# A change to a kernel

A Trainium2 kernel in Tile. Each change is traced through the code before it is run; then its result is given, and at the end why.

## The inputs

From the reference program:

~~~python
D_MODEL = 1024
BATCH = 1
SEQ = 256
DEPTH = 1
N_MEM = 256
EPS = 1e-6
FOX_HEADS = 8
FOX_HEAD_DIM = 64
FOX_WIDTH = FOX_HEADS * FOX_HEAD_DIM
Q_BLOCK = 128
GDN_HEADS = 4
GDN_HEAD_DIM = 128
GDN_WIDTH = GDN_HEADS * GDN_HEAD_DIM
CONV_WIDTH = 4
CHUNK = 64
MIX_WIDTH = FOX_WIDTH + GDN_WIDTH
IN_PROJ_SIZES = (FOX_WIDTH, FOX_WIDTH, FOX_WIDTH, FOX_HEADS,
                 GDN_WIDTH, GDN_WIDTH, GDN_WIDTH, GDN_WIDTH, GDN_HEADS, GDN_HEADS)
IN_PROJ_WIDTH = sum(IN_PROJ_SIZES)
SPLIT_POINTS = tuple(np.cumsum(IN_PROJ_SIZES)[:-1].tolist())
MEM_HEADS = 4
MEM_HEAD_DIM = D_MODEL // MEM_HEADS
D_FF = 2816
FFN_RESIDUAL_WEIGHT = 0.5
CONV_WIDTH_2 = D_MODEL
CONV_TAPS = 31
DIFF_HEADS = 8
DIFF_HEAD_DIM = 64
DIFF_V_DIM = 2 * DIFF_HEAD_DIM
QK_WIDTH = DIFF_HEADS * 2 * DIFF_HEAD_DIM
ATTN_WIDTH = DIFF_HEADS * DIFF_V_DIM
ROPE_THETA = 500000.0
ROPE_DIM = DIFF_HEAD_DIM // 4
IN_SIZES = (CONV_WIDTH_2, CONV_WIDTH_2, QK_WIDTH, QK_WIDTH, ATTN_WIDTH, D_MODEL, D_MODEL)
def setup_inputs(seed=0):
    out = dict(first_inputs(seed))
    for name, value in second_inputs(seed + 1).items():
        if name != "x":
            out[name + "_2"] = value
    return out
def setup_inputs(seed=0):
    import zlib
    import numpy as np
    out = dict(_drawn_inputs(seed))
    spreads = {}
    factors = {'ffn1_post_norm': 3.338,
     'gdn_out_norm': 3.304,
     'mix_post_norm': 2.901,
     'mem_pre_norm': 3.858,
     'mem_kv_norm': 2.733,
     'mem_post_norm': 3.343,
     'ffn2_pre_norm': 4.346,
     'ffn2_post_norm': 6.842,
     'norm1_g_2': 6.874,
     'conv_dw_b_2': 64.0,
     'conv_ln_g_2': 43.695,
     'conv_ln_b_2': 64.0,
     'b_pw2_2': 64.0,
     'q_norm_g_2': 8.0,
     'k_norm_g_2': 8.0,
     'lambda_q1_2': 64.0,
     'lambda_k1_2': 64.0,
     'lambda_q2_2': 8.0,
     'lambda_k2_2': 8.0,
     'subln_g_2': 39.775,
     'norm2_g_2': 6.784,
     'router_bias_2': 8.0}
    for name, (base, spread) in spreads.items():
        noise = np.random.default_rng([zlib.crc32(name.encode()), seed]).standard_normal(out[name].shape)
        drawn = base * np.exp(spread * noise) if base else spread * noise
        out[name] = __import__('jax').numpy.asarray(drawn.astype(out[name].dtype))
    for name, factor in factors.items():
        out[name] = (out[name] * factor).astype(out[name].dtype)
    return out
~~~

## The kernel

This version passes the check below. Parts that the changes do not touch are left out, as marked.

~~~python
import math
from contextlib import ExitStack
import concourse.bass as bass
from concourse import mybir
dt = mybir.dt
F32, F32R, I32 = dt.float32, dt.float32r, dt.int32
AF = mybir.ActivationFunctionType
ALU = mybir.AluOpType
AX = mybir.AxisListType
PSUM = bass.MemoryType.PSUM
P = 128
T = 256
D = 1024
# ... lines 14 to 26 stand in the diff
    import numpy as np
    c = np.zeros((P, CW), np.float32)
    def put(name, v):
        o, w = COFF[name]
        c[: v.shape[0], o : o + w] = v
    r, q = np.arange(P)[:, None], np.arange(P)[None, :]
    tri = r <= q
    same = r // 64 == q // 64
    put("ident", r == q)
    put("tri", tri)
    put("triblk", tri & same)
    put("blk1", same)
    put("gmask", np.where(tri & same, 0.0, NEG))
    put("lvl", np.concatenate(
        [(r // (2 * s) == q // (2 * s)) & (r % (2 * s) < s) & (q % (2 * s) >= s) for s in (1, 2, 4, 8, 16, 32)], 1))
    diag = np.where(r >= q, 0.0, NEG)
    put("fmask", np.concatenate([diag, 0 * diag, diag], 1))
    put("tris", r < q)
    put("iota1", np.broadcast_to(q + 1, (P, P)))
# ... lines 46 to 51 stand in the diff
    return np.power(500000.0, -np.arange(0, 16, 2) / 16.0).astype(np.float32)[None]
class Net:
    def __init__(self, tc, A, es):
# ... lines 55 to 61 stand in the diff
        self.ps = pool("ps", 8, space=PSUM)
        nc = self.nc
        self.ident = self.cst.tile([P, P], F32, name="ident")
        nc.sync.dma_start(self.ident, A["consts"][:, :P])
        self.mhalf = self.cst.tile([P, 64], F32, name="mhalf")
        nc.gpsimd.memset(self.mhalf, -0.5)
        self.ones = self.cst.tile([P, P], F32, name="ones")
        nc.gpsimd.memset(self.ones, 1.0)
        self.h = self.cst.tile([P, 2, D], F32, name="h")
    def c(self, name):
        o, w = COFF[name]
        return self.C[:, o - self.C0 : o - self.C0 + w]
    def load_consts(self, pool, first, last):
        self.C0 = COFF[first][0]
        n = sum(COFF[last]) - self.C0
        self.C = pool.tile([P, n], F32, name="C")
        self.nc.scalar.dma_start(self.C, self.A["consts"][:, self.C0 : self.C0 + n])
    def psum(self, name="ps"):
        return self.ps.tile([P, 512], F32, name=name, tag="ps")
    def rstd(self, ss, n, mean, out=None, mul=1.0):
        nc = self.nc
        w = ss.shape[-1]
        o = out if out is not None else self.act.tile([P, w], F32, name="rs", tag="rs", bufs=4)
        nc.gpsimd.tensor_scalar(o, ss, mean, EPS, ALU.mult, ALU.add)
        nc.gpsimd.tensor_tensor(o, o, self.mhalf[: o.shape[0], :w], ALU.pow)
# ... lines 87 to 89 left out
    def bcast(self, vec, n=D, tag="gB", bufs=2, eng=None):
        t = self.act.tile([P, n], F32, name=tag, tag=tag, bufs=bufs)
        (eng or self.nc.sync).dma_start(t, vec.broadcast_to([P, n]))
        return t
    def split(self, hi, lo, src):
        self.nc.scalar.copy(hi, src)
        self.nc.vector.tensor_sub(lo, src, hi.bitcast(F32))
    def transpose_split(self, src, hi, lo, t):
        nc = self.nc
        n = src.shape[-1] // P
        pt = self.psum("tp")
        for c in range(n):
            nc.tensor.transpose(pt[:, c * P : (c + 1) * P], src[:, c * P : (c + 1) * P], self.ident)
        pv = pt[:, : n * P].rearrange("p (c t) -> p c t", c=n)
        sl = slice(t * P, (t + 1) * P)
        self.split(hi[:, :, sl], lo[:, :, sl], pv)
    def xT(self, tag="xT", bufs=1, kc=8):
        hi = self.act.tile([P, kc, T], F32R, name=tag + "h", tag=tag + "h", bufs=bufs)
        lo = self.act.tile([P, kc, T], F32R, name=tag + "l", tag=tag + "l", bufs=bufs)
        return hi, lo
    def norm_T(self, src, gain, tag="xT"):
# ... lines 111 to 113 left out
        for t in range(2):
            for b in range(2):
                jk = self.act.tile([P, 512], F32, name="junk", tag="junk", bufs=1)
                nc.scalar.activation(jk, src[:, t, b * 512 : b * 512 + 512], AF.Square,
                                     accum_out=ss[:, t, b : b + 1])
        nc.vector.tensor_add(ss[:, :, 0], ss[:, :, 0], ss[:, :, 1])
        rs = self.rstd(ss[:, :, 0], D, 1.0 / D)
        hi, lo = self.xT(tag)
        for t in range(2):
            for b in range(2):
                xn = self.act.tile([P, 512], F32, name="xn", tag="xn", bufs=3)
                s = slice(b * 512, b * 512 + 512)
                nc.vector.scalar_tensor_tensor(xn, src[:, t, s], rs[:, t : t + 1], gB[:, s], ALU.mult, ALU.mult)
                self.transpose_split(xn, hi[:, 4 * b : 4 * b + 4], lo[:, 4 * b : 4 * b + 4], t)
        return hi, lo
    def post_norm(self, fps, gain, mul):
# ... lines 130 to 132 left out
        for t in range(2):
# ... lines 134 to 137 left out
            rs = self.rstd(ss[:, t, 0:1], D, 1.0 / D, mul=mul)
            for b in range(2):
                s = slice(b * 512, b * 512 + 512)
# ... lines 141 to 146 left out
        raw = self.wraw.tile([P, kc, n], F32, name="wraw", tag="wraw")
        nc.sync.dma_start(raw, ap.rearrange("(c p) n -> p c n", p=P))
        return self.wsplit(raw)
    def wsplit(self, raw):
        kc, n = raw.shape[1:]
        out = []
        st = min(kc, max(1, 1024 // n))
        for c in range(0, kc, st):
            hi = self.whi.tile([P, st, n], F32R, name="whi", tag="whi")
            lo = self.wlo.tile([P, st, n], F32R, name="wlo", tag="wlo")
            self.split(hi, lo, raw[:, c : c + st])
            out += [(hi[:, i], lo[:, i]) for i in range(st)]
        return out
# ... lines 160 to 172 left out
    def lin_wide(self, xT, W, last=True):
# ... lines 174 to 176 left out
        ps = [[self.psum("lw") for _ in range(2)] for _ in range(2)]
# ... lines 178 to 193 left out
    def ffn(self, n):
        nc, A = self.nc, self.A
        xT = self.norm_T(self.h, A[n + "_pre_norm"])
        wg, wu, wd = A[n + "_w_gate"][0], A[n + "_w_up"][0], A[n + "_w_down"][0]
        with self.tc.tile_pool(name="ffn", bufs=1) as pool:
            hh = pool.tile([P, DFF // P, T], F32R, name="hh")
            hl = pool.tile([P, DFF // P, T], F32R, name="hl")
# ... lines 201 to 231 left out
        pt = self.psum("tp")
# ... lines 233 to 237 left out
        return self.mp.tile([P, 4, P], F32, name=name, tag="w2", bufs=20)
    def mixer(self):
        nc, A, tc = self.nc, self.A, self.tc
        W = A["w_in"][0]
# ... lines 242 to 253 left out
    def gates(self, xT, W):
        nc, A, mp = self.nc, self.A, self.mp
# ... lines 256 to 260 left out
        wh = mp.tile([P, 8, 32], F32R, name="wsmh")
        wl = mp.tile([P, 8, 32], F32R, name="wsml")
        self.split(wh, wl, w)
        ps = self.psum("gt")
# ... lines 265 to 270 left out
        pt = self.psum("gtT")
# ... lines 272 to 309 left out
        tri, ones = self.c("tri"), self.ones
# ... lines 311 to 332 left out
        return dict(nF=nF, Fq=Fq, gl=gl, gcum=gcum, eg=eg, etail=etail, beta=beta)
    def gdn_inputs(self, xT, W, g):
        nc, A, mp = self.nc, self.A, self.mp
# ... lines 336 to 338 left out
        for gi, nm in enumerate(("k", "q", "v")):
# ... lines 340 to 351 left out
            for t in range(2):
# ... lines 353 to 355 left out
                pv = pt.rearrange("p (h d) -> p h d", h=4)
# ... lines 357 to 410 left out
    def gdn_decay(self, g, t, out):
        nc, mp = self.nc, self.mp
# ... lines 413 to 415 left out
        pg = self.psum("G")
        nc.tensor.matmul(pg, self.ones, gtri.rearrange("p h c -> p (h c)"), start=True, stop=True)
        pv = pg.rearrange("p (h c) -> p h c", h=4)
# ... lines 419 to 427 left out
        nc, mp = self.nc, self.mp
# ... lines 429 to 464 left out
        nc, mp = self.nc, self.mp
# ... lines 466 to 474 left out
        ps = [self.psum("fv") for _ in range(2)]
# ... lines 476 to 480 left out
    def fox(self, qkv, g, mT):
        nc, mp = self.nc, self.mp
        q, k, v = qkv
        fmask = self.c("fmask")
# ... lines 485 to 526 left out
    def gdn(self, g, tk, mT):
        nc, A, mp = self.nc, self.A, self.mp
# ... lines 529 to 531 left out
        S = None
        for t in range(2):
            TT = tk["TT", t]
            pu, pw = self.psum("u"), self.psum("w")
# ... lines 536 to 543 left out
            for hf in range(2):
# ... lines 545 to 548 left out
                else:
                    pv = self.psum("ws")
# ... lines 551 to 571 left out
                S = S2
# ... lines 573 to 583 left out
    def memory(self):
        nc, A, tc = self.nc, self.A, self.tc
        with tc.tile_pool(name="mem", bufs=1) as mp:
# ... lines 587 to 589 left out
            W = A["mem_w_kv"][0]
# ... lines 591 to 608 left out
            for h in range(4):
# ... lines 610 to 614 left out
                p = mp.tile([P, 2, T], F32, name="mp", tag="mp", bufs=2)
                mx = mp.tile([P, 2], F32, name="mmx", tag="mmx", bufs=2)
                sm = mp.tile([P, 2], F32, name="msm", tag="msm", bufs=2)
                pv = ps.rearrange("p (t k) -> p t k", t=2)
# ... lines 619 to 643 left out
        nc, A, tc = self.nc, self.A, self.tc
# ... lines 645 to 655 left out
                    w = self.wraw.tile([P, 2048], F32, name="wraw", tag="wraw")
# ... lines 657 to 675 left out
    def norm_mod_T(self, gain, i):
        nc, A = self.nc, self.A
        g = self.act.tile([8, P], F32, name="rowsT", tag="rowsT", bufs=2)
        nc.scalar.dma_start(g, gain.rearrange("o (c p) -> (o c) p", p=P))
        pt = self.psum("tp")
# ... lines 681 to 684 left out
        sh = self.modc[:, 8 * i : 8 * i + 8]
# ... lines 686 to 693 left out
        hi, lo = self.xT()
# ... lines 695 to 709 left out
    def block(self):
        nc, A, tc = self.nc, self.A, self.tc
        W = A["w_in_2"][0]
# ... lines 713 to 751 left out
        nc, A, mp = self.nc, self.A, self.mp
# ... lines 753 to 776 left out
    def conv_norm(self, y):
        nc, A, mp = self.nc, self.A, self.mp
# ... lines 779 to 786 left out
        pv = self.psum("var")
# ... lines 788 to 800 left out
        hi, lo = self.xT()
# ... lines 802 to 806 left out
    def rope_tables(self):
        nc, A, mp = self.nc, self.A, self.mp
        pi = mp.tile([P, 2], I32, name="posi")
# ... lines 810 to 832 left out
    def diff_proj(self, xT, W):
        nc, A, mp = self.nc, self.A, self.mp
        cs, sn = self.rope_tables()
        out = []
        for nm, c0, g, mul in (("q", 2048, "q_norm_g_2", 0.125), ("k", 3072, "k_norm_g_2", 1.0)):
# ... lines 838 to 841 left out
            for b in range(2):
                ps = [self.psum("dq") for _ in range(2)]
                self.lin_tok(xT, W, c0 + 512 * b, 512, ps)
                for t in range(2):
# ... lines 846 to 863 left out
                    for c in range(4):
                        nc.tensor.transpose(pt[:, c * P : (c + 1) * P],
                                            x[:, 2 * c : 2 * c + 2].rearrange("p g d -> p (g d)"), self.ident)
                    nc.scalar.copy(dT[:, 4 * b : 4 * b + 4, t * P : (t + 1) * P],
                                   pt.rearrange("p (c q) -> p c q", c=4))
            out.append(dT)
        v = mp.tile([P, 2, D], F32, name="dv")
        for b in range(2):
            ps = [self.psum("dv") for _ in range(2)]
            self.lin_tok(xT, W, 4096 + 512 * b, 512, ps)
# ... lines 874 to 876 left out
    def diff_attn(self, at, sg):
        nc, A, mp = self.nc, self.A, self.mp
        qT, kT, v = at
        lam = []
        for i in ("1", "2"):
            a = mp.tile([P, 64], F32, name="la" + i)
            b = mp.tile([P, 64], F32, name="lb" + i)
            nc.scalar.dma_start(a, A["lambda_q%s_2" % i].broadcast_to([P, 64]))
            nc.scalar.dma_start(b, A["lambda_k%s_2" % i].broadcast_to([P, 64]))
            e = mp.tile([P, 1], F32, name="le" + i)
            nc.vector.tensor_mul(a, a, b)
            nc.vector.tensor_reduce(e, a, AX.X, ALU.add)
            nc.scalar.activation(e, e, AF.Exp)
            lam.append(e)
# ... lines 891 to 894 left out
        nc.scalar.dma_start(gB, A["subln_g_2"].broadcast_to([P, P]))
        self.load_consts(mp, "fmask", "fmask")
        fm = self.C
        spans = ((0, 0, P), (1, P, 3 * P))
        for hg in range(2):
            po = [self.psum("do") for _ in range(2)]
            for j in range(4):
                h = hg * 4 + j
                s = mp.tile([P, 2, 3 * P], F32, name="ds", tag="ds", bufs=2)
                mx = mp.tile([P, 2, 2], F32, name="dmx", tag="dmx", bufs=2)
                sm = mp.tile([P, 2, 2], F32, name="dsm", tag="dsm", bufs=2)
                for m in range(2):
                    r = slice(64 * m, 64 * m + 64)
                    pS = self.psum("ds")
# ... lines 909 to 912 left out
                for t, a, e in spans:
                    nc.vector.tensor_reduce(mx[:, t], s[:, :, a:e], AX.X, ALU.max, negate=True)
# ... lines 915 to 925 left out
                for i in range(3):
                    nc.tensor.transpose(pp[:, i * P : (i + 1) * P], s[:, 0, i * P : (i + 1) * P], self.ident)
                aT = mp.tile([P, 3 * P], F32, name="daT", tag="daT", bufs=2)
                nc.scalar.copy(aT, pp[:, : 3 * P])
                vh = lambda t: v[:, t, h * P : (h + 1) * P]
                o = slice(j * P, (j + 1) * P)
# ... lines 932 to 934 left out
            for t in range(2):
# ... lines 936 to 939 left out
                nc.vector.tensor_reduce(ss, v4(jk), AX.X, ALU.add)
                rs = self.rstd(ss, P, 1.0 / P, mul=1.0 - LAMBDA_INIT)
                y = self.act.tile([P, 512], F32, name="xn", tag="xn", bufs=3)
                nc.vector.tensor_mul(v4(y), v4(po[t]), rs.unsqueeze(2).broadcast_to([P, 4, P]))
                nc.vector.tensor_mul(v4(y), v4(y), gB.unsqueeze(1).broadcast_to([P, 4, P]))
                d = sg[:, t, hg * 512 : (hg + 1) * 512]
                nc.vector.tensor_mul(d, d, y)
    def moe(self):
# ... lines 948 to 954 stand in the diff
            acc = self.shared(h2T)
            self.experts(h2t, U, acc)
            gB = self.mod_row(5)
            self.add_gated(acc, gB)
            self.overflow(h2t, U, gB)
    def moe_norm(self):
        nc, A, mp = self.nc, self.A, self.mp
        gB = self.bcast(A["norm2_g_2"])
        sB = self.mod_row(4)
        hB = mp.tile([P, 2048], F32, name="shB", tag="xeh", bufs=LB)[:, :D]
        nc.sync.dma_start(hB, self.modr[24:32, :].rearrange("c p -> (c p)").unsqueeze(0).broadcast_to([P, D]))
# ... lines 966 to 973 left out
        rs = self.rstd(ss[:, :, 0], D, 1.0 / D)
        hi, lo = self.xT()
        th = mp.tile([P, 2, D], F32R, name="h2h")
        tl = mp.tile([P, 2, D], F32R, name="h2l")
        for t in range(2):
            for b in range(2):
                s = slice(b * 512, b * 512 + 512)
                xn = self.act.tile([P, 512], F32, name="xn", tag="xn", bufs=3)
                nc.vector.scalar_tensor_tensor(xn, self.h[:, t, s], rs[:, t : t + 1], gB[:, s], ALU.mult, ALU.mult)
                nc.vector.tensor_add(xn, xn, hB[:, s])
                self.transpose_split(xn, hi[:, 4 * b : 4 * b + 4], lo[:, 4 * b : 4 * b + 4], t)
                self.split(th[:, t, s], tl[:, t, s], xn)
        return (hi, lo), (th, tl)
    def route(self, h2T):
        nc, A, mp = self.nc, self.A, self.mp
        xh, xl = h2T
        w = mp.tile([P, 8, 64], F32, name="wr")
        nc.scalar.dma_start(w, A["w_router_2"][0].rearrange("(c p) n -> p c n", p=P))
        wh = mp.tile([P, 8, 64], F32R, name="wrh")
        wl = mp.tile([P, 8, 64], F32R, name="wrl")
        self.split(wh, wl, w)
        ps = self.psum("rt")
        for k in range(8):
            nc.tensor.matmul(ps[:64, :T], wh[:, k], xh[:, k], start=k == 0, stop=False)
            nc.tensor.matmul(ps[:64, :T], wh[:, k], xl[:, k], start=False, stop=False)
            nc.tensor.matmul(ps[:64, :T], wl[:, k], xh[:, k], start=False, stop=k == 7)
        lg = mp.tile([64, T], F32, name="lg")
        nc.vector.tensor_copy(lg, ps[:64, :T])
        pt = self.psum("lgT")
        for t in range(2):
            nc.tensor.transpose(pt[:, t * 64 : t * 64 + 64], lg[:, t * P : (t + 1) * P], self.ident[:64, :64])
        mk = lambda n, w=64: mp.tile([P, 2, w], F32, name=n)
        bB = mp.tile([P, 64], F32, name="rbB")
        nc.scalar.dma_start(bB, A["router_bias_2"].broadcast_to([P, 64]))
        sc, ch = mk("scores"), mk("choice")
        nc.scalar.activation(sc, pt[:, : 2 * 64].rearrange("p (t e) -> p t e", t=2), AF.Sigmoid)
        nc.vector.tensor_add(ch, sc, bB.unsqueeze(1).broadcast_to([P, 2, 64]))
# ... lines 1011 to 1014 left out
        gs = mk("gs", 8)
        nc.vector.tensor_add(gs, m8[:, :, :, 0], m8[:, :, :, 1])
        c1 = mp.tile([P, 2, 8, 8], F32, name="rk1")
        c2 = mp.tile([P, 2, 8, 8], F32, name="rk2")
        gj = gs.unsqueeze(2).broadcast_to([P, 2, 8, 8])
        gi = gs.unsqueeze(3).broadcast_to([P, 2, 8, 8])
        nc.vector.tensor_tensor(c1, gj, gi, ALU.is_gt)
        nc.vector.tensor_tensor(c2, gj, gi, ALU.is_equal)
        low = self.c("low8").rearrange("p (i j) -> p i j", i=8).unsqueeze(1).broadcast_to([P, 2, 8, 8])
        nc.vector.tensor_mul(c2, c2, low)
        nc.vector.tensor_add(c1, c1, c2)
        gm = mk("gm", 8)
        nc.vector.tensor_reduce(gm, c1, AX.X, ALU.add)
        nc.vector.tensor_scalar(gm, gm, 3.5, None, ALU.is_lt)
        pen = mk("pen", 8)
        nc.vector.tensor_scalar(pen, gm, -1.0, -NEG, ALU.add, ALU.mult)
        g8 = lambda a: a.rearrange("p t (g e) -> p t g e", g=8)
        b8 = lambda a: a.unsqueeze(3).broadcast_to([P, 2, 8, 8])
        nc.vector.tensor_mul(g8(ch), g8(ch), b8(gm))
        nc.vector.tensor_add(g8(ch), g8(ch), b8(pen))
        v8, mr, sel = mk("v8", 8), mk("mr"), mk("sel")
# ... lines 1036 to 1038 left out
        nc.vector.tensor_tensor(sel, mr, ch, ALU.is_lt)
        gates, den = mk("gates"), mp.tile([P, 2], F32, name="den")
        nc.vector.tensor_mul(gates, sel, sc)
        nc.vector.tensor_reduce(den, gates, AX.X, ALU.add)
        nc.vector.reciprocal(den, den)
        for t in range(2):
            nc.vector.tensor_scalar(gates[:, t], gates[:, t], den[:, t : t + 1], 2.5, ALU.mult, ALU.mult)
        return sel, gates
# ... lines 1047 to 1053 stand in the diff
        nc.tensor.matmul(pp[:, 64:128], tris, sel[:, 1], start=False, stop=True)
        pc = self.psum("cnt")
        for t in range(2):
            nc.tensor.matmul(pc[:E, 0:1], sel[:, t], ones[:, 0:1], start=t == 0, stop=t == 1)
        pm = mp.tile([P, 2, E], F32, name="pm")
        nc.vector.scalar_tensor_tensor(pm, pp[:, 0:128].rearrange("p (t e) -> p t e", t=2), 1.0, sel,
                                       ALU.add, ALU.mult)
        pmT, gT = mp.tile([E, T], F32, name="pmT"), mp.tile([E, T], F32, name="gT")
        pt = self.psum("pmT")
# ... lines 1063 to 1122 stand in the diff
        self.lin_feat(h2T, A["w_sh_gu_2"][0], 0, ps)
        hh = mp.tile([P, 2, T], F32R, name="shh")
        hl = mp.tile([P, 2, T], F32R, name="shl")
        for m in range(2):
            s = self.act.tile([P, 512], F32, name="xn", tag="xn", bufs=3)[:, :T]
            nc.scalar.activation(s, ps[m][:, :T], AF.Silu)
            nc.vector.tensor_mul(s, s, ps[m + 2][:, :T])
            self.split(hh[:, m], hl[:, m], s)
        return self.lin_wide((hh, hl), A["w_sh_down_2"][0], last=False)
# ... lines 1132 to 1144 stand in the diff
            self.xi = 1 - self.xi
            tag = "xTh" if self.xi else "xTl"
            xe = [self.act.tile([P, 8, 256], F32, name="xe", tag=tag, bufs=1)[:, :, :n]]
        for c in range(0, 8, 2):
            ps = self.psum("gx")
            for i in range(2):
                f = slice((c + i) * P, (c + i + 1) * P)
                j = 0
                for t in range(2):
                    for h in (th, tl):
                        nc.tensor.matmul(ps[:, i * n : (i + 1) * n], h[:, t, f], G[:, t], start=j == 0, stop=j == 3)
                        j += 1
            pv = ps[:, : 2 * n].rearrange("p (i s) -> p i s", i=2)
            if L:
                self.split(xe[0][:, c : c + 2], xe[1][:, c : c + 2], pv)
            elif c % 4:
                nc.vector.tensor_copy(xe[0][:, c : c + 2], pv)
            else:
                nc.scalar.copy(xe[0][:, c : c + 2], pv)
# ... lines 1164 to 1177 stand in the diff
                nc.tensor.transpose(pt[:, b * T + t * P : b * T + (t + 1) * P],
                                    G[:, t, b * P : (b + 1) * P].bitcast(F32), self.ident)
# ... lines 1180 to 1223 stand in the diff
        for k in range(0, 8, 2):
            for i, (hi, lo) in enumerate(self.wsplit(w[k // 4][:, k % 4 : k % 4 + 2])):
                c = k + i
# ... lines 1227 to 1324 stand in the diff
                    nc.tensor.matmul(ps, g, yh, start=True, stop=False)
                    nc.tensor.matmul(ps, g, yl, start=False, stop=True)
                    s = slice(b * 512, b * 512 + 512)
# ... lines 1328 to 1333 stand in the diff
        for t in range(2):
            self.nc.sync.dma_start(o[:, t], self.h[:, t])
def _net(tc, A, stages):
    with ExitStack() as es:
        net = Net(tc, A, es)
        net.load_x()
# ... lines 1340 to 1360 left out
norm2_g_2 w_router_2 router_bias_2 w_exp_gu_2 w_exp_down_2 w_sh_gu_2 w_sh_down_2""".split()
_STAGES = ("ffn1", "mix", "mem", "ffn2", "blk", "moe")
def kernel(**inputs):
    import numpy as np
# ... lines 1365 to 1368 left out
    arrays, A = {}, {}
    for name in _NAMES:
        a = np.ascontiguousarray(inputs[name])
        arrays["in_" + name] = a
        A[name] = nc.dram_tensor("in_" + name, a.shape, dt.from_np(a.dtype), kind="ExternalInput").ap()
    for name, a in (("consts", _consts()), ("freqs", _freqs())):
        arrays["in_" + name] = a
        A[name] = nc.dram_tensor("in_" + name, a.shape, F32, kind="ExternalInput").ap()
    A["out"] = nc.dram_tensor("out_0", (1, T, D), F32, kind="ExternalOutput").ap()
# ... lines 1378 to 1381 left out
~~~

## The check

Each version is built for the chip and then run in the instruction-level simulator with its race detector on. The run must end, and the outputs must be finite and agree with the reference within bounds. A version can fail by a data race, a semaphore race, a deadlock, NaN or inf, wrong values, a read of memory that it has not written, or a refusal by the build. The simulator fills memory that was never written with NaN and refuses most reads of bytes that still belong to an earlier tile. Tile gives a tile its slot at its first write; tiles of one tag take their slots in the order in which the code first writes them, while other ready work may be reordered; a deadlock over slots is found when the kernel is built.

## Change 1, to the kernel above

~~~diff
--- before.py
+++ after.py
@@ -14,13 +14,15 @@
 EPS = 1e-6
 DFF = 2816
 NEG = -1e30
-NL, NS = 14, 40
-WX, LB = 0, 1
+NL, NS, NQ = 14, 10, 29
+Q0 = 4 * NL + 2 * (NS + NS % 2)
+NSUB = Q0 + 4 * ((NQ + 3) // 4)
+WX, LB = 1, 1
 LAMBDA_INIT = 0.8 - 0.6 * math.exp(0.0)
 TWO_PI = (6.28125, 0.0019350051879882812, 3.0199159819567533e-07)
 COFF, CW = {}, 0
 for _n, _w in (("ident", P), ("tri", P), ("triblk", P), ("blk1", P), ("gmask", P), ("lvl", 6 * P),
-               ("fmask", 3 * P), ("tris", P), ("iota1", P), ("low8", 64), ("ecol", 1)):
+               ("fmask", 3 * P), ("tris", P), ("iota1", P), ("low8", 64), ("ecol", 1), ("sel4", 4)):
     COFF[_n] = (CW, _w)
     CW += _w
 def _consts():
@@ -46,6 +48,7 @@
     i8, j8 = np.arange(64) // 8, np.arange(64) % 8
     put("low8", np.broadcast_to(j8 < i8, (P, 64)))
     put("ecol", np.arange(P)[:, None])
+    put("sel4", r // 32 == np.arange(4)[None])
     return c
 def _freqs():
     import numpy as np
@@ -55,7 +58,7 @@
         self.tc, self.nc, self.A, self.es = tc, tc.nc, A, es
         pool = lambda name, bufs, **k: es.enter_context(tc.tile_pool(name=name, bufs=bufs, **k))
         self.cst = pool("cst", 1)
-        self.wraw = pool("wraw", 6)
+        self.wraw = pool("wraw", 4)
         self.whi = pool("whi", 4)
         self.wlo = pool("wlo", 4)
         self.act = pool("act", 1)
@@ -948,7 +951,7 @@
         nc, A, tc = self.nc, self.A, self.tc
         with tc.tile_pool(name="moe", bufs=1) as mp:
             self.mp = mp
-            self.load_consts(mp, "tris", "ecol")
+            self.load_consts(mp, "tris", "sel4")
             h2T, h2t = self.moe_norm()
             sel, gates = self.route(h2T)
             U = self.units(sel, gates)
@@ -1047,7 +1050,7 @@
     def units(self, sel, gates):
         nc, mp = self.nc, self.mp
         tris, ones, jrow = self.c("tris"), self.ones, self.c("iota1")
-        E, NSUB = 64, 2 * NL + NS
+        E = 64
         pp = self.psum("pos")
         nc.tensor.matmul(pp[:, 0:64], tris, sel[:, 0], start=True, stop=True)
         nc.tensor.matmul(pp[:, 64:128], ones, sel[:, 0], start=True, stop=False)
@@ -1063,60 +1066,50 @@
         for t in range(2):
             nc.tensor.transpose(pt[:E, t * P : (t + 1) * P], pm[:, t], self.ident)
             nc.tensor.transpose(pt[:E, T + t * P : T + (t + 1) * P], gates[:, t], self.ident)
-        nc.vector.tensor_copy(pmT, pt[:E, :T])
+        nc.scalar.copy(pmT, pt[:E, :T])
         nc.scalar.copy(gT, pt[:E, T:])
         col = lambda n, w=1: mp.tile([E, w], F32, name=n)
-        c, n, a, rem = col("cnt"), col("nSL", 2), col("na"), col("rem")
+        c, n, rem = col("cnt"), col("nSLQ", 3), col("rem")
+        hS, nL, hQ = n[:, 0:1], n[:, 1:2], n[:, 2:3]
         nc.vector.tensor_copy(c, pc[:E, 0:1])
-        nc.vector.tensor_scalar(a, c, 192.5, None, ALU.is_gt)
-        nc.vector.scalar_tensor_tensor(n[:, 1:2], c, 64.5, a, ALU.is_gt, ALU.add)
-        nc.vector.scalar_tensor_tensor(rem, n[:, 1:2], -128.0, c, ALU.mult, ALU.add)
-        nc.vector.tensor_scalar(n[:, 0:1], rem, 0.5, None, ALU.is_gt)
+        nc.vector.tensor_scalar(nL, c, 192.5, None, ALU.is_gt)
+        nc.vector.scalar_tensor_tensor(nL, c, 64.5, nL, ALU.is_gt, ALU.add)
+        nc.vector.scalar_tensor_tensor(rem, nL, -128.0, c, ALU.mult, ALU.add)
+        nc.vector.tensor_scalar(hS, rem, 32.5, None, ALU.is_gt)
+        nc.vector.scalar_tensor_tensor(hQ, rem, 0.5, hS, ALU.is_gt, ALU.subtract)
         pi = self.psum("idx")
-        nc.tensor.matmul(pi[:E, 0:2], tris[:E, :E], n, start=True, stop=True)
-        nc.tensor.matmul(pi[:E, 2:4], ones[:E, :E], n, start=True, stop=True)
-        ix = col("ix", 4)
-        nc.vector.tensor_copy(ix, pi[:E, 0:4])
+        nc.tensor.matmul(pi[:E, 0:3], tris[:E, :E], n, start=True, stop=True)
+        nc.tensor.matmul(pi[:E, 3:6], ones[:E, :E], n, start=True, stop=True)
+        ix, ix1 = col("ix", 6), col("ix1", 3)
+        nc.vector.tensor_copy(ix, pi[:E, 0:6])
+        nc.vector.tensor_scalar(ix1, pi[:E, 0:3], 1.0, None, ALU.add)
         Sel, Off = col("Sel", NSUB), col("Off", NSUB)
+        nc.gpsimd.memset(Sel, 0.0)
+        nc.gpsimd.memset(Off, 0.0)
         d, g = col("ud", NL), col("ug", NL)
-        ix1 = col("ix1", 2)
-        nc.vector.tensor_scalar(ix1, ix[:, 0:2], 1.0, None, ALU.add)
         nc.vector.tensor_scalar(d, jrow[:E, :NL], ix1[:, 1:2], None, ALU.subtract)
-        nc.vector.tensor_scalar(g, d, n[:, 1:2], None, ALU.is_lt)
+        nc.vector.tensor_scalar(g, d, nL, None, ALU.is_lt)
         nc.vector.scalar_tensor_tensor(g, d, -0.5, g, ALU.is_gt, ALU.mult)
-        nc.vector.scalar_tensor_tensor(d, d, 128.0, g, ALU.mult, ALU.mult)
+        nc.vector.tensor_scalar(d, d, 128.0, None, ALU.mult)
+        for i in range(4):
+            nc.vector.tensor_copy(Sel[:, i : 4 * NL : 4], g)
+            nc.vector.tensor_scalar(Off[:, i : 4 * NL : 4], d, 32.0 * i, None, ALU.add)
+        n128 = col("n128")
+        nc.vector.tensor_scalar(n128, nL, 128.0, None, ALU.mult)
         for i in range(2):
-            nc.vector.tensor_copy(Sel[:, i : 2 * NL : 2], g)
-            nc.vector.scalar_tensor_tensor(Off[:, i : 2 * NL : 2], g, 64.0 * i, d, ALU.mult, ALU.add)
-        n128 = col("n128")
-        nc.vector.tensor_scalar(n128, n[:, 1:2], 128.0, None, ALU.mult)
-        nc.vector.tensor_scalar(Sel[:, 2 * NL :], jrow[:E, :NS], ix1[:, 0:1], n[:, 0:1], ALU.is_equal, ALU.mult)
-        nc.vector.tensor_scalar(Off[:, 2 * NL :], Sel[:, 2 * NL :], n128, None, ALU.mult)
+            o = slice(4 * NL + i, 4 * NL + 2 * NS, 2)
+            nc.vector.tensor_scalar(Sel[:, o], jrow[:E, :NS], ix1[:, 0:1], hS, ALU.is_equal, ALU.mult)
+            nc.vector.tensor_scalar(Off[:, o], Sel[:, o], n128, 32.0 * i, ALU.mult, ALU.add)
+        o = slice(Q0, Q0 + NQ)
+        nc.vector.tensor_scalar(Sel[:, o], jrow[:E, :NQ], ix1[:, 2:3], hQ, ALU.is_equal, ALU.mult)
+        nc.vector.tensor_scalar(Off[:, o], Sel[:, o], n128, None, ALU.mult)
+        nc.vector.tensor_mul(Off, Off, Sel)
         pid = self.psum("ids")
         nc.tensor.matmul(pid[:1, :NSUB], self.c("ecol")[:E], Sel, start=True, stop=True)
         ids = mp.tile([1, NSUB], I32, name="ids")
         nc.vector.tensor_copy(ids, pid[:1, :NSUB])
         Pu, gU = self.unit_cols(pmT, gT, Sel, Off, "s")
         return dict(ids=ids, Pu=Pu, gU=gU, pmT=pmT, gT=gT, n=n, ix=ix)
-    def unit_cols(self, pmT, gT, Sel, Off, tag):
-        nc, mp = self.nc, self.mp
-        E, n = Sel.shape
-        nOff = mp.tile([E, n], F32, name="nOff" + tag)
-        nc.vector.tensor_scalar(nOff, Off, -1.0, None, ALU.mult)
-        pu = self.psum("Pu")
-        pg = self.psum("gU")
-        for t in range(2):
-            s = slice(t * P, (t + 1) * P)
-            o = slice(t * n, (t + 1) * n)
-            nc.tensor.matmul(pu[:, o], pmT[:, s], Sel, start=True, stop=False)
-            nc.tensor.matmul(pu[:, o], self.ones[:E], nOff, start=False, stop=True)
-            nc.tensor.matmul(pg[:, o], gT[:, s], Sel, start=True, stop=True)
-        Pu = mp.tile([P, 2, n], F32, name="Pu" + tag)
-        nc.vector.tensor_copy(Pu, pu[:, : 2 * n].rearrange("p (t u) -> p t u", t=2))
-        gU = mp.tile([P, 2, n, 2], F32R, name="gU" + tag)
-        pv = pg[:, : 2 * n].rearrange("p (t u) -> p t u", t=2)
-        self.split(gU[:, :, :, 0], gU[:, :, :, 1], pv)
-        return Pu, gU
     def shared(self, h2T):
         nc, A, mp = self.nc, self.A, self.mp
         ps = [self.psum("sh") for _ in range(4)]
@@ -1132,13 +1125,12 @@
     def slots(self, h2t, Pu, gU, u0, nb, L):
         nc, mp = self.nc, self.mp
         th, tl = h2t
-        ns, n = 2 * nb, 128 * nb
+        ns, n = 4 * nb, 128 * nb
         G = mp.tile([P, 2, 256], F32R, name="G", tag="G", bufs=2)[:, :, :n]
         nc.vector.tensor_tensor(
-            G.rearrange("p t (u s) -> p t u s", s=64),
-            self.c("iota1")[:, 0:64].unsqueeze(1).unsqueeze(1).broadcast_to([P, 2, ns, 64]),
-            Pu[:, :, u0 : u0 + ns].unsqueeze(3).broadcast_to([P, 2, ns, 64]), ALU.is_equal)
-        xe = []
+            G.rearrange("p t (u s) -> p t u s", s=32),
+            self.c("iota1")[:, 0:32].unsqueeze(1).unsqueeze(1).broadcast_to([P, 2, ns, 32]),
+            Pu[:, :, u0 : u0 + ns].unsqueeze(3).broadcast_to([P, 2, ns, 32]), ALU.is_equal)
         if L:
             xe = [mp.tile([P, 8, 256], F32R, name="xe" + i, tag="xe" + i, bufs=LB)[:, :, :n] for i in "hl"]
         else:
@@ -1164,14 +1156,14 @@
         pg = self.psum("gg")
         for b in range(nb):
             for t in range(2):
-                nc.tensor.matmul(pg[:, 4 * b : 4 * b + 4], G[:, t, b * P : (b + 1) * P],
-                                 gU[:, t, u0 + 2 * b : u0 + 2 * b + 2].rearrange("p u i -> p (u i)"),
+                nc.tensor.matmul(pg[:, 8 * b : 8 * b + 8], G[:, t, b * P : (b + 1) * P],
+                                 gU[:, t, u0 + 4 * b : u0 + 4 * b + 4].rearrange("p u i -> p (u i)"),
                                  start=t == 0, stop=t == 1)
         gs = mp.tile([P, 2], F32, name="gsl", tag="gsl", bufs=4)
-        pv = pg[:, : 4 * nb].rearrange("p (b u i) -> p b u i", b=nb, u=2)
-        for i in range(2):
-            r = slice(64 * i, 64 * i + 64)
-            nc.vector.tensor_reduce(gs[r, :nb], pv[r, :, i], AX.X, ALU.add)
+        gm = mp.tile([P, 2, 4, 2], F32, name="gslm", tag="gslm", bufs=2)
+        nc.vector.tensor_mul(gm[:, :nb], pg[:, : 8 * nb].rearrange("p (b u i) -> p b u i", b=nb, u=4),
+                             self.c("sel4").unsqueeze(1).unsqueeze(3).broadcast_to([P, nb, 4, 2]))
+        nc.vector.tensor_reduce(gs[:, :nb], gm[:, :nb].rearrange("p b u i -> p b (u i)"), AX.X, ALU.add)
         pt = self.psum("GT")
         for b in range(nb):
             for t in range(2):
@@ -1180,44 +1172,43 @@
         GT = mp.tile([P, 2, T], F32R, name="GT", tag="GT", bufs=4)
         nc.scalar.copy(GT[:, :nb], pt[:, : nb * T].rearrange("p (b t) -> p b t", b=nb))
         return xe, GT, gs
-    def expert_weights(self, ids, u):
+    def expert_weights(self, ids, us):
         nc, A, mp = self.nc, self.A, self.mp
-        e = nc.sync.value_load(ids[0:1, u : u + 1], min_val=0, max_val=63)
-        gu = A["w_exp_gu_2"][0][bass.ds(e, 1)].rearrange("o (c p) n -> p (o c) n", p=P)
-        dn = A["w_exp_down_2"][0][bass.ds(e, 1)].rearrange("o (c p) n -> p (o c) n", p=P)
-        out = []
+        es = [nc.sync.value_load(ids[0:1, u : u + 1], min_val=0, max_val=63) for u in us]
+        out = [[] for _ in us]
         for i in range(3):
-            self.wi += 1
-            own = WX > 0 and self.wi % 2
-            pool, k = (mp, dict(tag="wx", bufs=WX)) if own else (self.wraw, dict(tag="wraw"))
-            sh = [P, 4, 512] if i < 2 else [P, 2, D]
-            w = pool.tile(sh, F32, name="wraw", **k)
-            nc.sync.dma_start(w, gu[:, 4 * i : 4 * i + 4] if i < 2 else dn)
-            out.append(w)
+            for j, e in enumerate(es):
+                self.wi += 1
+                own = WX > 0 and self.wi % 2
+                pool, k = (mp, dict(tag="wx", bufs=WX)) if own else (self.wraw, dict(tag="wraw"))
+                w = pool.tile([P, 4, 512] if i < 2 else [P, 2, D], F32, name="wraw", **k)
+                W = A["w_exp_gu_2"] if i < 2 else A["w_exp_down_2"]
+                src = W[0][bass.ds(e, 1)].rearrange("o (c p) n -> p (o c) n", p=P)
+                nc.sync.dma_start(w, src[:, 4 * i : 4 * i + 4] if i < 2 else src)
+                out[j].append(w)
         return out
-    def glu(self, ps, gate):
+    def glu(self, ps, gate, r):
         nc, mp = self.nc, self.mp
         s = mp.tile([P, 256], F32, name="es", tag="es", bufs=3)
-        nc.scalar.activation(s, ps[:, :256], AF.Silu)
-        nc.vector.scalar_tensor_tensor(s, s, gate, ps[:, 256:], ALU.mult, ALU.mult)
+        nc.scalar.activation(s[:r], ps[:r, :256], AF.Silu)
+        nc.vector.scalar_tensor_tensor(s[:r], s[:r], gate[:r], ps[:r, 256:], ALU.mult, ALU.mult)
         pt = self.psum("ehT")
         for c in range(2):
-            nc.tensor.transpose(pt[:, c * P : (c + 1) * P], s[:, c * P : (c + 1) * P], self.ident)
-        return pt[:, :256].rearrange("p (c s) -> p c s", c=2)
-    def ysplit(self, y):
+            nc.tensor.transpose(pt[:, c * r : (c + 1) * r], s[:r, c * P : (c + 1) * P], self.ident[:r, :r])
+        return pt[:, : 2 * r].rearrange("p (c s) -> p c s", c=2)
+    def ysplit(self, y, r=P):
         yh = self.mp.tile([P, 512], F32R, name="yh", tag="yh", bufs=2)
         yl = self.mp.tile([P, 512], F32R, name="yl", tag="yl", bufs=2)
-        self.split(yh, yl, y)
-        return yh, yl
-    def scatter(self, y, GT, acc, last=False):
+        self.split(yh[:r], yl[:r], y[:r])
+        return yh[:r], yl[:r]
+    def scatter(self, y, b, GT, acc, last, r=P):
         nc = self.nc
-        for b in range(2):
-            yh, yl = self.ysplit(y[b])
-            for t in range(2):
-                g = GT[:, t * P : (t + 1) * P]
-                nc.tensor.matmul(acc[t][b], g, yh, start=False, stop=False)
-                nc.tensor.matmul(acc[t][b], g, yl, start=False, stop=last)
-    def unit_L(self, w, xe, GT, gate, acc, last=False):
+        yh, yl = self.ysplit(y, r)
+        for t in range(2):
+            g = GT[:r, t * P : (t + 1) * P]
+            nc.tensor.matmul(acc[t][b], g, yh, start=False, stop=False)
+            nc.tensor.matmul(acc[t][b], g, yl, start=False, stop=last)
+    def unit_L(self, w, xe, GT, gate, put):
         nc, mp = self.nc, self.mp
         xh, xl = xe
         ps = self.psum("eg")
@@ -1227,98 +1218,124 @@
                 nc.tensor.matmul(ps, xh[:, c], hi, start=c == 0, stop=False)
                 nc.tensor.matmul(ps, xh[:, c], lo, start=False, stop=False)
                 nc.tensor.matmul(ps, xl[:, c], hi, start=False, stop=c == 7)
-        pt = self.glu(ps, gate)
+        pt = self.glu(ps, gate, P)
         hh = mp.tile([P, 2, P], F32R, name="ehh", tag="ehh", bufs=2)
         hl = mp.tile([P, 2, P], F32R, name="ehl", tag="ehl", bufs=2)
         self.split(hh, hl, pt)
-        y = [self.psum("y") for _ in range(2)]
-        for c in range(2):
-            for hi, lo in self.wsplit(w[2][:, c : c + 1]):
-                for b in range(2):
-                    o = slice(b * 512, b * 512 + 512)
-                    nc.tensor.matmul(y[b], hh[:, c], hi[:, o], start=c == 0, stop=False)
-                    nc.tensor.matmul(y[b], hh[:, c], lo[:, o], start=False, stop=False)
-                    nc.tensor.matmul(y[b], hl[:, c], hi[:, o], start=False, stop=c == 1)
-        if acc is None:
-            return y
-        self.scatter(y, GT, acc, last)
-    def unit_S(self, wa, wb, xe, GT, gate, acc, last=False):
+        for b in range(2):
+            y = self.psum("y")
+            for c, (hi, lo) in enumerate(self.wsplit(w[2][:, :, b * 512 : b * 512 + 512])):
+                nc.tensor.matmul(y, hh[:, c], hi, start=c == 0, stop=False)
+                nc.tensor.matmul(y, hh[:, c], lo, start=False, stop=False)
+                nc.tensor.matmul(y, hl[:, c], hi, start=False, stop=c == 1)
+            put(b, y)
+    def unit_cols(self, pmT, gT, Sel, Off, tag):
         nc, mp = self.nc, self.mp
+        E, n = Sel.shape
+        nOff = mp.tile([E, n], F32, name="nOff" + tag)
+        nc.vector.tensor_scalar(nOff, Off, -1.0, None, ALU.mult)
+        pu = self.psum("Pu")
+        pg = self.psum("gU")
+        for t in range(2):
+            s = slice(t * P, (t + 1) * P)
+            o = slice(t * n, (t + 1) * n)
+            nc.tensor.matmul(pu[:, o], pmT[:, s], Sel, start=True, stop=False)
+            nc.tensor.matmul(pu[:, o], self.ones[:E], nOff, start=False, stop=True)
+            nc.tensor.matmul(pg[:, o], gT[:, s], Sel, start=True, stop=True)
+        Pu = mp.tile([P, 2, n], F32, name="Pu" + tag)
+        nc.vector.tensor_copy(Pu, pu[:, : 2 * n].rearrange("p (t u) -> p t u", t=2))
+        gU = mp.tile([P, 2, n, 2], F32R, name="gU" + tag)
+        pv = pg[:, : 2 * n].rearrange("p (t u) -> p t u", t=2)
+        self.split(gU[:, :, :, 0], gU[:, :, :, 1], pv)
+        return Pu, gU
+    def unit_multi(self, ws, n, xe, GT, gate, put):
+        nc, mp = self.nc, self.mp
+        r = n * len(ws)
         ps = self.psum("eg")
         for k in range(8):
-            for i, w in ((0, wa), (1, wb)):
-                r = slice(64 * i, 64 * i + 64)
-                nc.tensor.matmul(ps[r], xe[:, k, r], w[k // 4][:, k % 4], start=k == 0, stop=k == 7)
-        pt = self.glu(ps, gate)
+            for i, w in enumerate(ws):
+                o = slice(n * i, n * i + n)
+                nc.tensor.matmul(ps[o], xe[:, k, o], w[k // 4][:, k % 4], start=k == 0, stop=k == 7)
+        pt = self.glu(ps, gate, r)
         hT = mp.tile([P, 2, P], F32, name="ehT", tag="ehT", bufs=2)
-        nc.scalar.copy(hT, pt)
-        y = [self.psum("y") for _ in range(2)]
+        nc.scalar.copy(hT[:, :, :r], pt)
         for b in range(2):
+            y = self.psum("y")
             for c in range(2):
-                for i, w in ((0, wa), (1, wb)):
-                    r = slice(64 * i, 64 * i + 64)
-                    nc.tensor.matmul(y[b][r], hT[:, c, r], w[2][:, c, b * 512 : b * 512 + 512],
+                for i, w in enumerate(ws):
+                    o = slice(n * i, n * i + n)
+                    nc.tensor.matmul(y[o], hT[:, c, o], w[2][:, c, b * 512 : b * 512 + 512],
                                      start=c == 0, stop=c == 1)
-        self.scatter(y, GT, acc, last)
+            put(b, y)
     def experts(self, h2t, U, acc):
         ids, Pu, gU = U["ids"], U["Pu"], U["gU"]
         self.wi, self.xi = 0, 0
-        nS = NS // 2
-        seq = []
-        for i in range(max(NL, nS)):
-            seq += [("L", i)] * (i < NL) + [("S", i)] * (i < nS)
+        nS, nQ = (NS + 1) // 2, (NQ + 3) // 4
+        seq = [((i + 0.5) / NL, "L", i) for i in range(NL)]
+        seq += [((i + 0.4) / nS, "S", i) for i in range(nS)]
+        seq += [((i + 0.3) / nQ, "Q", i) for i in range(nQ)]
+        seq = [q[1:] for q in sorted(seq)]
+        first = dict(L=0, S=4 * NL, Q=Q0)
+        cnt = dict(L=NL, S=nS, Q=nQ)
         ready = {}
         for q, (kind, i) in enumerate(seq):
             last = q == len(seq) - 1
-            L = kind == "L"
-            u0 = 2 * i if L else 2 * NL + 2 * i
-            if i % 2 == 0:
-                nb = min(2, (NL if L else nS) - i)
-                ready[kind] = self.slots(h2t, Pu, gU, u0, nb, L)
+            nb = 2 if kind == "L" else 1
+            u0 = first[kind] + 4 * i
+            if i % nb == 0:
+                ready[kind] = self.slots(h2t, Pu, gU, u0, min(nb, cnt[kind] - i), kind == "L")
             xe, GT, gs = ready[kind]
-            j = i % 2
+            j = i % nb
             xj = [x[:, :, j * P : (j + 1) * P] for x in xe]
-            if L:
-                w = self.expert_weights(ids, u0)
-                self.unit_L(w, xj, GT[:, j], gs[:, j : j + 1], acc, last)
+            GTj, gate = GT[:, j], gs[:, j : j + 1]
+            if kind == "L":
+                w = self.expert_weights(ids, [u0])[0]
+                self.unit_L(w, xj, GTj, gate, lambda b, y: self.scatter(y, b, GTj, acc, last))
             else:
-                wa = self.expert_weights(ids, u0)
-                wb = self.expert_weights(ids, u0 + 1)
-                self.unit_S(wa, wb, xj[0], GT[:, j], gs[:, j : j + 1], acc, last)
+                n = 64 if kind == "S" else 32
+                k = min(NS - 2 * i, 2) if kind == "S" else min(NQ - 4 * i, 4)
+                ws = self.expert_weights(ids, [u0 + n // 32 * v for v in range(k)])
+                self.unit_multi(ws, n, xj[0], GTj, gate,
+                                lambda b, y: self.scatter(y, b, GTj, acc, last, n * k))
     def overflow(self, h2t, U, gB):
         nc, mp, tc = self.nc, self.mp, self.tc
         E = 64
         n, ix = U["n"], U["ix"]
         col = lambda nm, w=1: mp.tile([E, w], F32, name="ov" + nm)
-        cnt, nx, xs, ok, nxi = col("c"), col("n", 2), col("x", 3), col("k", 3), mp.tile([1, 1], I32, name="ovi")
+        cnt, nx, xs, ok, nxi = col("c"), col("n", 4), col("x", 4), col("k", 4), mp.tile([1, 1], I32, name="ovi")
         nc.vector.memset(cnt, 0.0)
-        nc.vector.tensor_scalar(nx[:, 0:1], ix[:, 2:3], -float(NS), 0.0, ALU.add, ALU.max)
-        nc.vector.tensor_scalar(nx[:, 1:2], ix[:, 3:4], -float(NL), 0.0, ALU.add, ALU.max)
-        nc.vector.tensor_add(nxi, nx[0:1, 0:1], nx[0:1, 1:2])
+        for i, cap in enumerate((NS, NL, NQ)):
+            nc.vector.tensor_scalar(nx[:, i : i + 1], ix[:, 3 + i : 4 + i], -float(cap), 0.0, ALU.add, ALU.max)
+        nc.vector.tensor_add(nx[:, 3:4], nx[:, 0:1], nx[:, 1:2])
+        nc.vector.tensor_add(nxi, nx[0:1, 2:3], nx[0:1, 3:4])
         nc.vector.tensor_scalar(xs[:, 0:1], ix[:, 0:1], -float(NS), nx[:, 1:2], ALU.add, ALU.add)
+        nc.vector.tensor_scalar(xs[:, 2:3], ix[:, 2:3], -float(NQ), nx[:, 3:4], ALU.add, ALU.add)
         for i in range(2):
-            nc.vector.tensor_scalar(xs[:, i + 1 : i + 2], ix[:, 1:2], i - float(NL), None, ALU.add)
-            nc.vector.tensor_scalar(ok[:, i + 1 : i + 2], n[:, 1:2], i + 0.5, None, ALU.is_gt)
+            o = slice(2 * i + 1, 2 * i + 2)
+            nc.vector.tensor_scalar(xs[:, o], ix[:, 1:2], i - float(NL), None, ALU.add)
+            nc.vector.tensor_scalar(ok[:, o], n[:, 1:2], i + 0.5, None, ALU.is_gt)
         nc.vector.tensor_scalar(ok[:, 0:1], ix[:, 0:1], NS - 0.5, n[:, 0:1], ALU.is_gt, ALU.mult)
+        nc.vector.tensor_scalar(ok[:, 2:3], ix[:, 2:3], NQ - 0.5, n[:, 2:3], ALU.is_gt, ALU.mult)
         total = nc.values_load(nxi[0:1, 0:1], min_val=0, max_val=96)
         with tc.For_i(0, total):
-            hit, sel, off = col("h", 3), col("s", 2), col("o", 2)
+            hit, sel, off = col("h", 4), col("s", 4), col("o", 4)
             nc.vector.scalar_tensor_tensor(hit, xs, cnt, ok, ALU.is_equal, ALU.mult)
             nc.vector.tensor_reduce(sel[:, 0:1], hit, AX.X, ALU.add)
-            nc.vector.tensor_copy(sel[:, 1:2], sel[:, 0:1])
-            nc.vector.scalar_tensor_tensor(off[:, 0:1], hit[:, 0:1], n[:, 1:2], hit[:, 2:3], ALU.mult, ALU.add)
+            nc.vector.tensor_copy(sel[:, 1:4], sel[:, 0:1].broadcast_to([E, 3]))
+            nc.vector.tensor_add(off[:, 0:1], hit[:, 0:1], hit[:, 2:3])
+            nc.vector.scalar_tensor_tensor(off[:, 0:1], off[:, 0:1], n[:, 1:2], hit[:, 3:4], ALU.mult, ALU.add)
             nc.vector.tensor_scalar(off[:, 0:1], off[:, 0:1], 128.0, None, ALU.mult)
-            nc.vector.scalar_tensor_tensor(off[:, 1:2], sel[:, 0:1], 64.0, off[:, 0:1], ALU.mult, ALU.add)
+            for i in range(1, 4):
+                nc.vector.scalar_tensor_tensor(off[:, i : i + 1], sel[:, 0:1], 32.0 * i, off[:, 0:1], ALU.mult, ALU.add)
             pid = self.psum("ids")
             nc.tensor.matmul(pid[:1, :1], self.c("ecol")[:E], sel[:, 0:1], start=True, stop=True)
             ids = mp.tile([1, 1], I32, name="oid")
             nc.vector.tensor_copy(ids, pid[:1, :1])
             Pu, gU = self.unit_cols(U["pmT"], U["gT"], sel, off, "o")
             xe, GT, gs = self.slots(h2t, Pu, gU, 0, 1, True)
-            w = self.expert_weights(ids, 0)
-            y = self.unit_L(w, xe, GT[:, 0], gs[:, 0:1], None)
-            for b in range(2):
-                yh, yl = self.ysplit(y[b])
+            w = self.expert_weights(ids, [0])[0]
+            def put(b, y):
+                yh, yl = self.ysplit(y)
                 for t in range(2):
                     ps = self.psum("ov")
                     g = GT[:, 0, t * P : (t + 1) * P]
@@ -1328,6 +1345,7 @@
                     v = self.act.tile([P, 512], F32, name="xn", tag="xn", bufs=3)
                     nc.vector.tensor_mul(v, ps, gB[:, s])
                     nc.vector.tensor_add(self.h[:, t, s], self.h[:, t, s], v)
+            self.unit_L(w, [x[:, :, :P] for x in xe], GT[:, 0], gs[:, 0:1], put)
             nc.vector.tensor_scalar(cnt, cnt, 1.0, None, ALU.add)
     def store(self):
         o = self.A["out"][0].rearrange("(t p) d -> p t d", p=P)
~~~

### Trace

1. The hunks, in order.
- Constants: NS 10, NQ 29, Q0 = 56 + 20 = 76, NSUB = 76 + 32 = 108; WX 0 to 1 turns on tag "wx".
- New constant "sel4", 4 columns, loaded by `load_consts(mp, "tris", "sel4")`.
- Pool "wraw": 6 slots to 4.
- `units`: three classes (S, L, Q); Sel/Off [64,108] memset on GpSimd, then strided writes; pmT copied by ScalarE.
- `unit_cols` moved, body unchanged.
- `slots`: 32-wide sub-slots, pg columns 8 per block, new tag "gslm".
- `expert_weights`: takes a list; allocates part-major across experts.
- `glu`, `ysplit`, `scatter`: row count r.
- `unit_L`, `unit_multi`: one PSUM y per b, callback `put`.
- `experts`: new sequence with Q units of up to 4 experts.
- `overflow`: four classes of hit, four sub-columns.

2. How many weight slots exist? `own = WX > 0 and self.wi % 2` sends odd wi to `dict(tag="wx", bufs=WX)`, one slot, and even wi to "wraw", four slots. Consecutive tiles alternate. Before the change WX = 0 and all tiles used six "wraw" slots; `unit_S` held at most wa and wb, six tiles.

3. The sequence. nS = 5, nQ = 8, NL = 14. Keys: L0 0.5/14 = 0.0357, Q0 0.3/8 = 0.0375, S0 0.4/5 = 0.08, L1 0.107. Order begins L0, Q0, S0, L1.

4. L0: does one "wx" slot suffice? wi = 1, 2, 3: w[0] in wx, w[1] in wraw, w[2] in wx. w[0] is read by `self.wsplit(w[k // 4][:, k % 4 : k % 4 + 2])` for k = 0, 2; after those splits it is released and w[2] takes the slot. w[2] is read only by `self.wsplit(w[2][:, :, b * 512 : ...])` later, and nothing that reads w[0] depends on it. The splits of w[0] do not need w[1] or w[2]. L0 resolves, serialised.

5. Q0: k = min(29 - 0, 4) = 4, n = 32, us = [76, 77, 78, 79]. The loops `for i in range(3): for j, e in enumerate(es): self.wi += 1` give:
- i=0: j0 wi=4 wraw, j1 wi=5 wx, j2 wi=6 wraw, j3 wi=7 wx.
- i=1: wi 8 to 11, same pattern; i=2: wi 12 to 15, same.
So ws[1][0] and ws[3][0] both carry tag "wx" with one slot, ws[1][0] written first.

6. When is ws[1][0] released? Its readers are `nc.tensor.matmul(ps[o], xe[:, k, o], w[k // 4][:, k % 4], start=k == 0, stop=k == 7)` for k = 0..3, i = 1. Traced order is (k0,i0), (k0,i1), (k0,i2), (k0,i3), (k1,i0), (k1,i1) and so on. (k0,i3) needs ws[3][0], whose DMA needs the slot of ws[1][0], which is freed only after (k3,i1).
Is (k1,i1) bound to follow (k0,i3)? They write partitions 96–127 and 32–63 of the same PSUM tile `ps`, one bank. Tile tracks dependencies per bank of a tensor, and two TensorE instructions on one bank keep queue order. The Trainium skill, "TensorE: Matmul & The Clock Gate", states that matmuls start and finish in program order; with the queue order of this one bank kept, a waiting (k0,i3) holds back the later matmuls into `ps`. With that order kept: DMA ws[3][0] waits on (k3,i1), which follows (k0,i3), which waits on DMA ws[3][0]. That is a cycle.
The remaining escape is a scheduler that treats the disjoint quadrants as independent and issues the i=1 chain ahead of i=3; step 7 tests it.

7. Would free reordering resolve it? "wx" write order: ws[1][0], ws[3][0], ws[1][1], ws[3][1], ws[1][2], ws[3][2]. The first four could run as i1 k0–3, i3 k0–3, i1 k4–7, i3 k4–7. Then ws[1][2] takes the slot. Its readers are `nc.tensor.matmul(y[o], hT[:, c, o], w[2][:, c, b * 512 : b * 512 + 512], ...)` for b = 0 and b = 1, with a separate `y = self.psum("y")` per b. ws[3][2] waits for the b=1 readers. y(b=1) needs a "ps" slot: 8 slots, 4 held by `acc`; y(b=0) and y(b=1) can both be live. On the even side, "wraw" has ws[0][0], ws[2][0], ws[0][1], ws[2][1] in four slots, the down tiles following after release. So an ideal reordering has an order; the cycle rests on the same-bank order of step 6, which is the documented behaviour for one PSUM tile.

8. S0 under that same order: wi 16 to 21, j0 wraw, j1 wx for all three parts. ws[1][0] is read by k 0..3, ws[1][1] first by (k4,i1), later in order; ws[1][2] in the y stage. No cycle here. After L1 shifts parity, Q units put j0 and j2 on "wx", with (k0,i2) waiting on (k3,i0): the same cycle as step 6.

9. Operand legality in `unit_multi`. Outputs `ps[o]` start at partitions 0, 32, 64, 96 with M = 32, K = 128, N = 512 fp32, one bank. The Trainium skill, "PSUM — Partial Sum Buffer", states that a first matmul clears written-bits only in the quadrants it writes, so four groups with `start=k == 0` in four quadrants stay independent. Q7 has k = min(29 - 28, 4) = 1, r = 32: `s[:r]`, `ps[:r]`, `hT[:, :, :r]`, `y[:r]` read only rows or columns written by i = 0, and `slots` writes all rows of `GT[:, :nb]`.

10. `slots`. pg groups b = 0, 1 run one after the other, columns 0–7 then 8–15; the second start clears bits, data stays. `gm[:, :nb]` multiplies a PSUM input by "sel4" (loaded, last in COFF), and the reduce sums 8 values of which the row's own 32-block pair survives. Largest u0 + ns is 104 + 4 = 108 = NSUB; the last S unit reads columns 72–75 < Q0.

11. `units`. Sel and Off are fully written by `nc.gpsimd.memset` before the strided writes, covering pad columns 105–107. `nc.vector.tensor_mul(Off, Off, Sel)` zeroes unselected offsets. pu and pg use 2 × 108 = 216 columns ≤ 512. hQ = (rem > 0.5) − hS is 0 or 1. pi columns 0–2 and 3–5 are single matmuls.

12. Space. "wraw" loses two 8 KiB slots, "wx" adds one 8 KiB slot, the small tiles add under 4 KiB: net decrease. `overflow`: totals sit in ix columns 3–5, xs and ok columns 0–3 are all written; its `unit_L` follows step 4. The value of `total`, bounded by 96, depends on routing data that is not printed.

13. Weighing. The first fault met is at build time, in Q0, the second unit: two gate/up tiles share the single "wx" slot while matmuls into one PSUM bank, kept in traced order, need both before the first is released. It does not depend on data. Only a scheduler that reorders same-bank matmuls by quadrant would avoid it. The forecast is a slot deadlock found when the kernel is built.

Verdict before the run: it deadlocks (chance of passing: 12 in 100).

### Result

The version deadlocked.

~~~text
DeadlockException: Deadlock detected!
Tile wraw_9281 (needed by I-9282, InstDMACopy from kernel.py::1187) is waiting for a slot of tag 'wx' of pool 'moe' (bufs=1); all of that tag's slots are held by wraw_9277.
Tile G_9804 (needed by I-9805, InstTensorTensor from kernel.py::1130) is waiting for a slot of tag 'G' (without tag= or offset=, a tile's tag is its name) of pool 'moe' (bufs=2); all of that tag's slots are held by G_9374, G_9614.
If the tiles on a line above must be live at the same time, raise bufs= for their tag or give some of them another tag.
  line 1396, in kernel: with tile.TileContext(nc) as tc:
~~~

## Trying a fix

Step 6 of the trace found this fault: `wraw_9277` is `ws[1][0]` and `wraw_9281` is `ws[3][0]` in Q0, both on the single "wx" slot. The later `G_9804` wait follows from that stall. A repair that keeps the Q units of four experts, the loops of `expert_weights` and `unit_multi` and the one PSUM tile must let four consecutive weight tiles be live.

~~~diff
--- before.py
+++ after.py
@@ -1180,5 +1180,5 @@
             for j, e in enumerate(es):
                 self.wi += 1
-                own = WX > 0 and self.wi % 2
+                own = self.wi % (WX + 4) < WX
                 pool, k = (mp, dict(tag="wx", bufs=WX)) if own else (self.wraw, dict(tag="wraw"))
                 w = pool.tile([P, 4, 512] if i < 2 else [P, 2, D], F32, name="wraw", **k)
~~~

One tile in five now takes "wx" and the other four take "wraw", so any five consecutive expert weight tiles can be live at once. A part of a Q unit is at most four tiles, whose readers need at most three tiles after any of them, so the cycle is gone. No slot or byte is added. The risks left are four loaded expert numbers live at once, and row counts of 32 in `scatter`. Chance of passing: 82 in 100.

The patched version passed the check.

The run confirms that the cycle over "wx" is gone; the patched version was not run on a chip. The patch cures the fault: with no slot added, the two tags act as a ring of five. It gives up the even split between the tags. That four consecutive weight tiles must be live holds while `for i in range(3)` in `expert_weights` and `for k in range(8)` in `unit_multi` stay outermost and the four experts of a Q unit write one PSUM tile. The literal 4 in `WX + 4` has to come down if the count in `pool("wraw", 4)` does; a larger pool does not force a change.

## Why change 1 failed

The deciding rule, as the check states it: tiles of one tag are first written in code order, and each takes its slot then. A slot that is still held frees only after its tile's last use, so no reader may wait, even through queue order, for a later tile that needs that slot. Before the change `WX` was 0, and six "wraw" slots held all six tiles of a `unit_S` pair.

On a chip. The build stops while the instructions are being ordered, so no program exists and nothing reaches a chip.

The trace in hindsight. Steps 5 and 6 decided it, and both hold.

Step 8 is right for Q1 to Q4, but not for every later Q unit, in "After L1 shifts parity, Q units put j0 and j2 on "wx"". After L1 wi is 24 (3 + 12 + 6 + 3). L2 (key 0.179) and S1 (key 0.28) come after Q1 (key 0.1625), so Q1 runs wi 25 to 36 with j0 and j2 odd. The claim holds for Q2 to Q4 too. Q5 and Q6 start at wi 106 and 130 and return to j1 and j3, which would close the same cycle.

Step 6 rested on matmuls into one `ps` tile keeping traced order. The deadlock shows that the reordering of step 7 did not rescue this build. In the patched version that order is harmless, because the four tiles of one k-step fit together.

To carry over. When a change interleaves the reads of several tiles of one tag, as this matmul loop does with the experts' weights, count per pool tag how many of them must be live at once, in allocation order, and compare that with the tag's `bufs`.
